# A change to a kernel

A Trainium2 kernel in raw Bass. Each change is traced through the code before it is run; then its result is given, and at the end why.

## The inputs

From the reference program:

~~~python
D_MODEL = 1024
BATCH = 1
SEQ = 1024
DEPTH = 1
MEM_LEN = 256
EPS = 1e-6
NEG = -1e30
MAX_POS_OFFSET = 4096
MLA_HEADS = 4
MLA_NOPE = 64
MLA_ROPE = 32
MLA_V = 64
MLA_Q_RANK = 192
MLA_KV_RANK = 128
MLA_OUT = MLA_HEADS * MLA_V
ROPE_THETA = 10000.0
LRU_WIDTH = 512
LRU_BLOCKS = 8
LRU_BLOCK = LRU_WIDTH // LRU_BLOCKS
CONV_W = 4
LRU_C = 8.0
DIFF_HEADS = 4
DIFF_DK = 32
DIFF_DV = 2 * DIFF_DK
DIFF_QK = DIFF_HEADS * 2 * DIFF_DK
DIFF_OUT = DIFF_HEADS * DIFF_DV
MIX_WIDTH = MLA_OUT + LRU_WIDTH + DIFF_OUT
IN_SPLITS = (
    MLA_Q_RANK,
    MLA_Q_RANK + MLA_KV_RANK,
    MLA_Q_RANK + MLA_KV_RANK + MLA_ROPE,
    MLA_Q_RANK + MLA_KV_RANK + MLA_ROPE + LRU_WIDTH,
    MLA_Q_RANK + MLA_KV_RANK + MLA_ROPE + 2 * LRU_WIDTH,
    MLA_Q_RANK + MLA_KV_RANK + MLA_ROPE + 2 * LRU_WIDTH + DIFF_QK,
    MLA_Q_RANK + MLA_KV_RANK + MLA_ROPE + 2 * LRU_WIDTH + 2 * DIFF_QK,
)
N_BUCKETS = 32
MAX_DIST = 128
CROSS_HEADS = 4
CROSS_DH = D_MODEL // CROSS_HEADS
~~~

The reference program's inputs, by name, type and shape:

~~~text
x: float32 [1, 1024, 1024]
mem: float32 [1, 256, 1024]
positions: int32 [1, 1024]
rel_bias: float32 [32, 4]
norm_mix: float32 [1, 1024]
w_in: float32 [1, 1024, 2144]
mla_q_norm: float32 [1, 192]
mla_w_uq: float32 [1, 192, 384]
mla_kv_norm: float32 [1, 128]
mla_w_ukv: float32 [1, 128, 512]
lru_conv_w: float32 [1, 4, 512]
lru_conv_b: float32 [1, 512]
lru_w_a: float32 [1, 8, 64, 64]
lru_b_a: float32 [1, 8, 64]
lru_w_x: float32 [1, 8, 64, 64]
lru_b_x: float32 [1, 8, 64]
lru_lambda: float32 [1, 512]
diff_lambda: float32 [1, 4, 32]
diff_norm: float32 [1, 64]
out_norm_mla: float32 [1, 256]
out_norm_lru: float32 [1, 512]
w_out: float32 [1, 1024, 1024]
norm_cross: float32 [1, 1024]
norm_mem: float32 [1, 1024]
w_cq: float32 [1, 1024, 1024]
w_ckv: float32 [1, 1024, 2048]
w_co: float32 [1, 1024, 1024]
norm_ffn: float32 [1, 1024]
peer_w_q: float32 [1, 1024, 1024]
peer_keys: float32 [1, 2, 128, 64]
peer_u: float32 [1, 16384, 1024]
peer_v: float32 [1, 16384, 1024]
norm_final: float32 [1024]
~~~

## The kernel

This version passes the check below. Parts that the changes do not touch are left out, as marked.

~~~python
import math
from contextlib import ExitStack
import concourse.bass as bass
import numpy as np
from concourse import mybir
F32 = mybir.dt.float32
I32 = mybir.dt.int32
U32 = mybir.dt.uint32
ALU = mybir.AluOpType
ACT = mybir.ActivationFunctionType
AX_X = mybir.AxisListType.X
P = 128
D = 1024
KT = D // P
SEQ = 1024
NB = SEQ // P
MEM = 256
MT = MEM // P
EPS = 1e-6
NEG = -1e30
MLA_H, NOPE, ROPE, MLA_V = 4, 64, 32, 64
Q_RANK, KV_RANK = 192, 128
MLA_SCALE = 1.0 / math.sqrt(NOPE + ROPE)
ROPE_THETA = 10000.0
LRU_W, LRU_G, CONV_W = 512, 64, 4
LT = LRU_W // P
DIFF_H, DK, DV = 4, 32, 64
# ... lines 28 to 32 left out
HEADS, NKEYS, TOPK = 8, 128, 16
EXPERTS = HEADS * TOPK
HALF = 512
# ... lines 36 to 40 left out
MEM_SLICES = 4 * KT
# ... lines 42 to 47 left out
COL, N_COLS = {}, 0
# ... lines 49 to 221 left out
GATE_LAG = 1
DIAG_LAG = STEP + 2
SUM_LAG = STEP + 5
# ... lines 225 to 229 left out
NEAR = 4
# ... lines 231 to 234 left out
def program(nc, x, wstream, columns, w_uq, w_ukv, w_gates, keys_t, ffn_gain, final_gain, mem, positions, pos_cols,
            rel_bias, diff_lambda, peer_u, peer_v, out):
    with ExitStack() as ctx:
        def sb(name, shape, dt=F32):
            return ctx.enter_context(nc.sbuf_tensor(name, shape, dt))
        def pb(name, cols):
            return ctx.enter_context(nc.psum_tensor(name, [P, cols], F32))
# ... lines 242 to 246 left out
        ident = sb("ident", [P, P])
        ones = sb("ones", [P, P])
# ... lines 249 to 251 left out
        wukv = sb("wukv", [P, 2, MLA_H * NOPE])
        wgate = sb("wgate", [P, 2, LT, P])
        keys = sb("keys", [P, 2 * NKEYS])
        mem_k = sb("mem_k", [P, KT, MEM])
        mem_v = sb("mem_v", [P, MT, D])
        k_mla = sb("k_mla", [NOPE + ROPE, MLA_H, SEQ])
        v_mla = sb("v_mla", [P, NB, MLA_H * MLA_V])
        k_diff = sb("k_diff", [P, 2, SEQ])
# ... lines 260 to 266 stand in the diff
        e1 = sb("e1", [P, D])
        pT = sb("pT", [P, KT, P])
        bias_t = sb("bias_t", [P, 2, SEQ])
# ... lines 270 to 286 left out
        dots = sb("dots", [P, EXPERTS])
# ... lines 288 to 294 left out
        latent_n = feat_a[:, 3 * P:6 * P].rearrange("p (a t) -> p a t", a=3)
# ... lines 296 to 300 left out
        lru_x = e0[:, 0:512].rearrange("p (a t) -> p a t", a=LT)
        lru_a = e0[:, 512:1024].rearrange("p (a t) -> p a t", a=LT)
        lru_t = e1[:, 0:512].rearrange("p (a t) -> p a t", a=LT)
# ... lines 304 to 315 left out
        near = SEQ - P
        curve = [rows[:, 2 * h:2 * h + 2, :].rearrange("p a c -> p (a c)") for h in range(DIFF_H + 1)]
        ahead = rows[:, 13, :]
        away_i, away, by_away = rows[:, 13, 0:1], rows[:, 13, 1:2], rows[:, 13, 2:2 + DIFF_H]
        limits, reached = rows[:, 13, 64:65 + BUCKETS], rows[:, 13, 128:129 + BUCKETS]
# ... lines 321 to 332 stand in the diff
        packed = nc.dram_tensor("packed", (BLOCK_SLICES // 2, P, 2 * HALF), F32, kind="Internal").ap()
        rope_d = nc.dram_tensor("rope_rows", (2, ROPE, SEQ), F32, kind="Internal").ap()
        cols_in, rows_in, pos_in, mem_in = sem("cols_in"), sem("rows_in"), sem("pos_in"), sem("mem_in")
# ... lines 336 to 342 left out
        dve_step, act_step, pool_step = sem("dve_step"), sem("act_step"), sem("pool_step")
        prep_step, out_step, any_step, top_step = (sem(n) for n in ("prep_step", "out_step", "any_step", "top_step"))
        cleared = sem("cleared")
        pre = {n: sem("pre_" + n) for n in
               ("square", "xs", "turned", "memT", "k_out", "v_out", "abs", "exp", "lamsum",
                "lamexp", "rope_arg", "rope_done", "rope_stored", "band", "stored", "flag", "steps", "limits", "on_diag", "curve_ps",
                "curve", "blank", "decays", "spread")}
# ... lines 350 to 353 left out
        proj_out = [sem(f"proj_out{g}") for g in range(5)]
        lat_sq, lat_sum, lat_n = sem("lat_sq"), sem("lat_sum"), sem("lat_n")
        up_q, up_k, up_v, q_swap, q_nope, q_rope, k_rope, kv_out = (sem(n) for n in (
# ... lines 357 to 361 left out
        p_turned, pT_made, pv_ps = sem("p_turned"), sem("pT_made"), sem("pv_ps")
# ... lines 363 to 365 left out
        c_ps, c_max, c_exp, c_norm, c_turned, c_pT, co_ps, co_out = (sem(n) for n in (
# ... lines 367 to 373 left out
        u_used, v_used = sem("u_used"), sem("v_used")
# ... lines 375 to 377 left out
        class Steps:
# ... lines 379 to 382 left out
            def note(self, ins):
                ins.then_inc(self.sem, 1)
                self.n += 1
            def settle(self, eng):
                eng.wait_ge(self.sem, self.origin + self.n)
            def run(self, eng, ins):
                self.note(ins)
                self.settle(eng)
# ... lines 391 to 394 left out
        def bc(ap, shape):
            return ap.broadcast_to(shape)
# ... lines 397 to 425 left out
            def run(self, front, b):
                for name, self.first, self.last in spans():
                    if name in front:
                        if self.bp is not None:
                            self.ahead = iter(self.stops[self.body][name])
                        self.part(0)
                        front[name](b)
                self.to(FRONT_END)
# ... lines 434 to 444 left out
        def ends_block(bp, p, at):
            return p == at and not (isinstance(bp, int) and bp == 0)
# ... lines 447 to 455 stand in the diff
        block = ctx.enter_context(nc.Block())
        @block.sync
        def _(sp):
            def load_pair(i, n):
                ge(sp, w_used, n - 2 * W_RING + 2)
                dst = w_ring[:, slot_of(n), :]
                if n < MEM_SLICES + BLOCK_SLICES:
                    dst, src = dst.rearrange("p (s c) -> p s c", s=2), wstream[i:i + 2].rearrange("s p c -> p s c")
                else:
                    src = packed[(i - MEM_SLICES) // 2]
                sp.dma_start(dst, src).then_inc(w_landed[slot_of(n)], 16)
            def pack(first, last):
                for i in range(first, last):
                    src = wstream[MEM_SLICES + 2 * i:MEM_SLICES + 2 * i + 2].rearrange("s p c -> p s c")
# ... lines 470 to 477 left out
            for t in range(MT):
                sp.dma_start(mem_x[t][:, :], mem[t * P:(t + 1) * P, :]).then_inc(mem_in, 16)
# ... lines 480 to 482 left out
            sp.dma_start(wuq[0:Q_RANK - P, 1, :], w_uq[0:Q_RANK - P, 1, :]).then_inc(consts_in, 16)
            sp.dma_start(wukv[:, :, :], w_ukv).then_inc(consts_in, 16)
            sp.dma_start(wgate[:, :, :, :], w_gates).then_inc(consts_in, 16)
# ... lines 486 to 496 left out
            def store_curves():
                sp.wait_ge(pre["blank"], DIFF_H + 2)
                sp.wait_ge(pre["curve"], DIFF_H)
                for h in range(DIFF_H, -1, -1):
                    sp.dma_start(slanted[h, :, 0:CURVE], curve[h]).then_inc(pre["stored"], 16)
            def store_rows():
# ... lines 503 to 508 left out
                with sp.Else():
                    for reg, value in ((row_at, P), (col_at, 0), (row_step, P), (col_step, 0)):
                        sp.reg_mov(reg, value)
                    with sp.Fori(0, NB) as b:
                        for h in range(DIFF_H + 1):
                            sp.wait_ge(ones_made, 1)
                            sp.wait_ge(pre["band"], b * (DIFF_H + 1) + (h + 1))
                            sp.dma_start(bias_rows[h, bass.ds(b * P + P, P), 0:SEQ], rows[:, h, :]).then_inc(pre["stored"], 16)
# ... lines 517 to 522 left out
            def load_bias(b, h):
                turn = (h + 1) % (DIFF_H + 1)
                at, left = sp.snap(row_at, min_val=0, max_val=SEQ), sp.snap(col_at, min_val=0, max_val=SEQ)
# ... lines 526 to 536 left out
            def load_x(b):
                sp.wait_ge(ones_made, 1)
                ge(sp, bias_used, b * (DIFF_H + 1) - 1)
                sp.dma_start(x_in[:, :], x[bass.ds(b * P, P), :]).then_inc(x_landed, 16)
            def load_rope(b):
# ... lines 542 to 544 left out
                sp.dma_start(rope_t[NOPE:NOPE + ROPE, :, :],
                             rope_d[:, :, bass.ds(b * P, P)].rearrange("c r t -> r c t")).then_inc(rope_landed, 16)
# ... lines 547 to 589 left out
            def load_gain(b):
                sp.wait_ge(ones_made, 1)
                sp.wait_ge(handed, b + 1)
                sp.dma_start(xs[:, :], final_gain.partition_broadcast(P)).then_inc(gain_landed, 16)
# ... lines 594 to 612 left out
        def _(pool):
            pool.memset(ident[:, :], 0.0).then_inc(pool_step, 1)
# ... lines 615 to 628 left out
            pool.memset(curve[DIFF_H][:, 0:SEQ], 0.0).then_inc(pre["blank"], 1)
            for h in range(DIFF_H, -1, -1):
                pool.memset(curve[h][:, SEQ:CURVE], NEG).then_inc(pre["blank"], 1)
            waited = dict.fromkeys((u_used, v_used, v_added, ids_handed, v_ids_handed), 0)
# ... lines 633 to 635 left out
            def gather_u(j):
                wait_next(u_used)
                pool.indirect_dma_start(u_rows[:, j % G_RING, :], None, peer_u,
                                        bass.IndirectOffsetOnAxis(ap=ids_u[:, j:j + 1], axis=0)).then_inc(u_landed[j % G_RING], 16)
            def gather_v(j):
# ... lines 641 to 645 left out
                pool.indirect_dma_start(v_rows[:, j % G_RING, :], None, peer_v,
                                        bass.IndirectOffsetOnAxis(ap=ids[:, j:j + 1], axis=0)).then_inc(v_landed[j % G_RING], 16)
# ... lines 648 to 661 left out
            def bias_of(add, wait, dist, mask, dst, heads):
# ... lines 663 to 677 left out
            with pool.Else():
# ... lines 679 to 692 left out
                pool.wait_ge(pre["steps"], 1)
                pool.wait_ge(pre["curve_ps"], 1)
                pool.iota(ahead.bitcast(I32), [[1, SEQ]], base=0, channel_multiplier=-1).then_inc(ahead_made, 1)
# ... lines 696 to 726 left out
        def _(pe):
            def slice_of(n):
                if n % 2 == 0:
                    pe.wait_ge(w_landed[slot_of(n)], 16 * landings(n))
                return w_ring[:, slot_of(n), n % 2 * HALF:(n % 2 + 1) * HALF]
            def mem_slice(i):
                return slice_of(IN_SLICES + i)
            def block_slice(b, i):
                return slice_of(place(b, i))
# ... lines 736 to 742 stand in the diff
                    pe.wait_ge(pre["xs"], t + 1)
                    for k in range(KT):
                        ins = pe.transpose((ps_sum, ps_s)[t][:, k * P:(k + 1) * P], mem_x[t][:, k * P:(k + 1) * P], ident[:, :])
                    ins.then_inc(pre["turned"], 1)
            def mem_piece(i):
                if i == 0:
                    pe.wait_ge(pre["memT"], 2 * MT)
                if i < 2 * KT:
                    f, half = i // 2, i % 2
# ... lines 752 to 754 left out
                    at = (f // 2) % 2 * HALF + (f % 2) * MEM
# ... lines 756 to 766 left out
                ins.then_inc(w_used, 1)
            def opening(p):
                for i in pieces(p):
# ... lines 770 to 776 stand in the diff
                pe.wait_ge(scaled, b + 1)
                for g in range(2):
                    turn_half(feat_a, g)
# ... lines 780 to 782 left out
            def col_tile(b, i, dst, lhs=hT, second=None):
                for half in range(2):
                    if half and second is not None:
                        pe.wait_ge(hT_made, second)
# ... lines 787 to 791 left out
            def project(b, g, first, n):
                for i in range(n):
# ... lines 794 to 796 left out
                    if i == 0 and g >= 2:
                        pe.wait_ge(proj_out[g - 2], b + 1)
                    dst = ps_p[g % 2][:, i * P:(i + 1) * P]
                    if g < 4:
                        col_tile(b, first + i, dst)
                    else:
                        for half in range(2):
                            w = block_slice(b, 2 * (first + i) + half).rearrange("p (k c) -> p k c", k=4)
                            for k in range(4):
                                kt = 4 * half + k
                                ins = pe.matmul(dst, hT[:, kt, :], w[:, k, :], start=(kt == 0), stop=(kt == KT - 1))
# ... lines 808 to 817 stand in the diff
                for h in range(MLA_H):
                    dst = ps_p[1][:, h * P:(h + 1) * P]
                    pe.matmul(dst, wuq[:, 0, h * P:(h + 1) * P], latent_n[:, 0, :], start=True, stop=False)
                    ins = pe.matmul(dst, wuq[0:64, 1, h * P:(h + 1) * P], latent_n[0:64, 1, :], start=False, stop=True)
                ins.then_inc(up_q, 1)
                pe.wait_ge(proj_out[4], b + 1)
                for h in range(MLA_H):
# ... lines 825 to 849 stand in the diff
                return [(c, min(c + 512, n)) for c in range(0, n, 512)]
            def scores(b, n):
                ge(pe, s_max, 12 * b + n)
                for c0, c1 in key_spans(b):
                    if n < MLA_H:
                        ins = pe.matmul(ps_s[:, c0:c1], q_mla[0:NOPE + ROPE, n, :], k_mla[:, n, c0:c1], start=True, stop=True)
                    else:
                        half = n - MLA_H
# ... lines 858 to 861 left out
            def values(b, m, bank, v, h):
                pe.wait_ge(pT_made, 16 * b + (2 * m + 2))
                for t in range(key_tiles(b)):
                    ins = pe.matmul(bank[:, h * DV:(h + 1) * DV], pT[:, t, :], v[:, t, h * DV:(h + 1) * DV],
                                    start=(t == 0), stop=(t == key_tiles(b) - 1))
                ins.then_inc(pv_ps, 1)
            def mla(b, h):
                if h == 0:
                    pe.wait_ge(q_nope, b + 1)
                    pe.wait_ge(q_rope, b + 1)
                    pe.wait_ge(k_rope, b + 1)
                    pe.wait_ge(kv_out, 2 * b + 2)
                    scores(b, 0)
                scores(b, h + 1)
                pace.part(0.4)
# ... lines 877 to 885 stand in the diff
                if h < DIFF_H - 1:
# ... lines 887 to 902 stand in the diff
                    for kt in range(KT):
                        if kt % 4 == 0:
# ... lines 905 to 910 left out
                        pe.matmul(ps_s[:, n * 512:(n + 1) * 512], lhs[:, kt, :], w, start=(kt == 0), stop=(kt == KT - 1)).then_inc(w_used, 1)
# ... lines 912 to 924 left out
            def cross_scores(b):
                pe.wait_ge(q_out, 4 * b + 2)
                pe.wait_ge(out_added, 4 * b + 2)
                for h in range(CROSS_H):
                    for j in range(2):
                        ins = pe.matmul(ps_s[:, h * MEM:(h + 1) * MEM], feat_q[:, 2 * h + j, :], mem_k[:, 2 * h + j, :],
                                        start=(j == 0), stop=(j == 1))
                ins.then_inc(c_ps, 1)
            def cross_mix(b):
                pace.part(0.3)
# ... lines 935 to 941 stand in the diff
                for f in range(KT):
                    for m in range(MT):
                        ins = pe.matmul(ps_p[f // 4][:, (f % 4) * P:(f % 4 + 1) * P], mem_v[:, m, f * P:(f + 1) * P],
                                        pT[:, 2 * (f // 2) + m, :], start=(m == 0), stop=(m == MT - 1))
# ... lines 946 to 991 left out
            def second_project():
                project(0, 1, 3, 4)
# ... lines 994 to 1000 stand in the diff
                mla(0, 0)
            pace = Pace(add_row, opening, TENSOR_STOPS)
# ... lines 1003 to 1011 left out
        def _(act):
            def copy(dst, src, scale=1.0):
                return act.activation(dst, src, ACT.Copy, scale=scale)
            def square_x(b, n):
# ... lines 1016 to 1019 left out
                act.activation((xs if n else e1)[:, :], (x_next if n else x_in)[:, :], ACT.Square, accum_out=small[:, n:n + 1]).then_inc(squared, 1)
            def square_mem():
                for t in range(MT):
                    act.wait_ge(mem_in, 16 * MT)
                    if t:
                        act.wait_ge(pre["square"], t)
                    act.activation(pT[:, :, :].rearrange("p a b -> p (a b)"), mem_x[t][:, :], ACT.Square,
                                   accum_out=small[:, 122 + t:123 + t]).then_inc(pre["square"], 1)
# ... lines 1028 to 1035 stand in the diff
                act.wait_ge(pre["lamsum"], 1)
                act.activation(lam_t[:, 2:4], lam_t[:, 0:2], ACT.Exp).then_inc(pre["lamexp"], 1)
            def spread_angles():
                act.wait_ge(cols_in, 16)
                at, own = slice(COL["freq"], COL["freq"] + 2), slice(NOPE, NOPE + ROPE)
                for a in (0, 1, 3):
                    copy(cols[a * ROPE:(a + 1) * ROPE, at], cols[own, at]).then_inc(pre["spread"], 1)
# ... lines 1043 to 1051 left out
            def opening(p):
                for i in pieces(p - 1):
# ... lines 1054 to 1059 left out
                    elif i in (3 * KT, 4 * KT):
                        n = i // KT - 3
                        act.wait_ge(w_used, IN_SLICES + 2 * KT + KT * (n + 1))
                        for t in range(MT):
                            copy(mem_v[:, t, n * 512:(n + 1) * 512], ps_sum[:, t * 512:(t + 1) * 512]).then_inc(pre["v_out"], 1)
            def project_0(b):
# ... lines 1066 to 1068 left out
                copy(k_swap[NOPE:NOPE + ROPE, :], ps_p[0][96:128, P:2 * P]).then_inc(proj_out[0], 1)
            def project_1(b):
# ... lines 1071 to 1073 left out
                copy(k_diff[:, :, bass.ds(b * P, P)], ps_p[1][:, 2 * P:4 * P].rearrange("p (a t) -> p a t", a=2)).then_inc(proj_out[1], 1)
            def project_2(b):
                pace.part(1)
                act.wait_ge(w_used, products(b, 22))
                copy(conv_in[:, :, CONV_W - 1:], ps_p[0][:, :].rearrange("p (a t) -> p a t", a=LT)).then_inc(proj_out[2], 1)
            def project_3(b):
# ... lines 1080 to 1082 left out
                act.activation(gelu_g.rearrange("p a t -> p (a t)"), ps_p[1][:, :], ACT.Gelu).then_inc(proj_out[3], 1)
            def project_4(b):
                pace.part(1)
                act.wait_ge(w_used, products(b, 34))
                copy(v_diff[:, bass.ds(b, 1), :].rearrange("p a c -> p (a c)"), ps_p[0][:, 0:2 * P]).then_inc(proj_out[4], 1)
            def mla_up(b):
                act.wait_ge(up_q, b + 1)
                copy(e1[NOPE:NOPE + ROPE, 0:512], ps_p[1][96:128, :]).then_inc(q_swap, 1)
                copy(q_mla[0:NOPE, :, :].rearrange("p a t -> p (a t)"), ps_p[1][0:NOPE, :], MLA_SCALE).then_inc(q_nope, 1)
# ... lines 1092 to 1105 stand in the diff
                for i in range(LT):
                    act.activation(lru_a[:, i, :], lru_t[:, i, :], ACT.Exp, bias=lru_c[:, i:i + 1], scale=lru_c[:, i:i + 1])
                for i in range(LT):
                    ins = act.activation(lru_t[:, i, :], lru_t[:, i, :], ACT.Tanh, bias=lru_c[:, LT + i:LT + i + 1],
# ... lines 1110 to 1113 left out
                act.activation(lru_t.rearrange("p a t -> p (a t)"), lru_t.rearrange("p a t -> p (a t)"), ACT.Sqrt).then_inc(root_out, 1)
            def exp_scores(b, n, buf):
                act.wait_ge(s_max, 12 * b + n + 1)
                keys_n = key_tiles(b) * P
# ... lines 1118 to 1126 stand in the diff
                pace.part(0.4)
                out_pT(b, h)
            def diff(b, h):
                exp_scores(b, 4 + 2 * h, e0)
# ... lines 1131 to 1134 left out
            def queries(b, n):
                for g in range(2):
                    pace.part((g + 1) / 2)
                    act.wait_ge(w_used, products(b, (50, 82)[n] + 8 * (g + 1)))
                    copy(feat_a[:, g * 512:(g + 1) * 512], ps_p[g][:, :], CROSS_SCALE if n == 0 else 1.0).then_inc(q_out, 1)
            def cross_scores(b):
                act.wait_ge(c_max, b + 1)
                for h in range(CROSS_H):
                    ins = act.activation(e0[:, h * MEM:(h + 1) * MEM], ps_s[:, h * MEM:(h + 1) * MEM], ACT.Exp,
                                         bias=small[:, 64 + h:65 + h], scale=small[:, 5:6], accum_out=small[:, 68 + h:69 + h])
                ins.then_inc(c_exp, 1)
            def cross_mix(b):
# ... lines 1147 to 1153 stand in the diff
                    copy(feat_b[:, g * 512:(g + 1) * 512], ps_p[g][:, :]).then_inc(co_out, 1)
            def peer_scores(b):
                act.wait_ge(rooted, b + 1)
                for g in range(2):
                    act.wait_ge(k_ps, 2 * b + g + 1)
                    copy((e0, e1)[g][:, :], ps_s[:, :], small[:, 105:106]).then_inc(k_out, 1)
# ... lines 1160 to 1175 left out
            def position(bp, p):
                if p % STEP == STEP - 1 and p < EXPERTS:
                    s = p // STEP
                    act.wait_ge(u_used, bp * EXPERTS + (G_RING + (s + 1) * STEP))
                    act.activation(acts[:, s * STEP:(s + 1) * STEP], dots[:, s * STEP:(s + 1) * STEP], ACT.Gelu).then_inc(acts_made, 1)
# ... lines 1181 to 1185 left out
                if j is not None and not on_vector(j):
# ... lines 1187 to 1190 left out
                    act.activation(diag[:, n % 4, :], ident[:, :], ACT.Copy, scale=coef[:, j:j + 1]).then_inc(diag_made, 1)
# ... lines 1192 to 1195 left out
            def store_out(bp):
                act.wait_ge(ones_made, 1)
                act.wait_ge(fin_made, bp + 1)
                act.dma_start(out[bass.ds(bp * P, P), :], x_cur[:, :]).then_inc(fin_stored, 16)
# ... lines 1200 to 1225 left out
        def _(dve):
            steps = Steps(dve_step)
            scores_waited, keys_waited, top_waited = (counter(dve, n) for n in ("scores_waited", "keys_waited", "top_waited"))
            def run(ins):
                steps.run(dve, ins)
# ... lines 1231 to 1251 left out
            def first_columns():
                dve.memset(ones[:, :], 1.0).then_inc(ones_made, 1)
# ... lines 1254 to 1256 left out
                dve.tensor_tensor(lam4, col("lam", 0, LT), neg4, ALU.max).then_inc(pre["abs"], 1)
                dve.wait_ge(pre["abs"], 1)
            def buckets():
# ... lines 1260 to 1270 left out
                for h in range(DIFF_H):
                    dve.tensor_scalar(on_diag[:, h, :], ident[:, :], by_away[:, h:h + 1], None, ALU.mult).then_inc(pre["on_diag"], 1)
            def scale_mem():
                for t in range(MT):
# ... lines 1275 to 1277 left out
                    dve.tensor_scalar(mem_x[t][:, :], mem_x[t][:, :], small[:, 125:126], None, ALU.mult).then_inc(pre["xs"], 1)
                    dve.wait_ge(pre["xs"], t + 1)
            def gain_mem():
                for t in range(MT):
                    dve.wait_ge(pre["turned"], t + 1)
                    for g in range(2):
                        dve.tensor_tensor(mem_t[:, 4 * g:4 * g + 4, t * P:(t + 1) * P],
                                          (ps_sum, ps_s)[t][:, g * 512:(g + 1) * 512].rearrange("p (a t) -> p a t", a=4),
                                          bc(col("mem", 4 * g, 4).unsqueeze(2), [P, 4, P]), ALU.mult).then_inc(pre["memT"], 1)
# ... lines 1287 to 1313 left out
            def lambdas():
# ... lines 1315 to 1320 left out
                dve.tensor_tensor(steps_t[:, :], table[:, DIFF_H:], table[:, 0:(BUCKETS - 1) * DIFF_H], ALU.subtract)\
                   .then_inc(pre["steps"], 1)
# ... lines 1323 to 1357 left out
            def next_norm(b):
                scale_x(b)
                pace.part(0.7)
                for g in range(2):
# ... lines 1362 to 1368 stand in the diff
                gain_x(b, n, 1)
                root_x(b, n, (5, 105)[n - 1])
                if n == 2:
                    dve.nop().then_inc(rooted, 1)
            def latents(b):
                dve.wait_ge(proj_out[0], b + 1)
# ... lines 1375 to 1382 stand in the diff
                dve.scalar_tensor_tensor(latent_n[0:64, 1, :], latent[0:64, 1, :], col("qn", 1)[0:64, :], pT[0:64, 5, :],
                                         ALU.mult, ALU.mult)
                dve.scalar_tensor_tensor(latent_n[:, 2, :], latent[:, 2, :], col("kvn"), pT[:, 6, :], ALU.mult, ALU.mult)\
                   .then_inc(lat_n, 1)
            def mla_up(b):
# ... lines 1388 to 1391 left out
                dve.tensor_tensor(k_mla[rr, :, bass.ds(b * P, P)], bc(pT[rr, 3:4, :], [ROPE, MLA_H, P]),
                                  bc(pT[rr, 4:5, :], [ROPE, MLA_H, P]), ALU.add).then_inc(k_rope, 1)
# ... lines 1394 to 1401 left out
                dve.tensor_tensor(q_mla[rr, :, :], straight, swapped, ALU.add).then_inc(q_rope, 1)
            def conv(b):
                dve.wait_ge(proj_out[2], b + 1)
# ... lines 1405 to 1413 left out
            def gates(b):
# ... lines 1415 to 1420 left out
                dve.scalar_tensor_tensor(lru_t, lru_x, 1.0, lru_t, ALU.add, ALU.mult).then_inc(root_in, 1)
# ... lines 1422 to 1428 left out
                steps.note(dve.tensor_copy(h_last[:, :], lru_x[:, :, P - 1]))
                dve.wait_ge(proj_out[3], b + 1)
                run(dve.tensor_tensor(lru_i, lru_x, gelu_g, ALU.mult))
                dve.tensor_tensor(lru_t, lru_i, lru_i, ALU.mult).then_inc(lru_sq, 1)
# ... lines 1433 to 1439 stand in the diff
                ins.then_inc(lru_done, 1)
                dve.wait_ge(lru_done, b + 1)
# ... lines 1442 to 1456 left out
            def diff(b, h):
# ... lines 1458 to 1472 left out
                dve.scalar_tensor_tensor(e0[:, 0:keys_n], e1[:, 0:keys_n], small[:, 74:75], e0[:, 0:keys_n], ALU.mult, ALU.add)\
                   .then_inc(w_done, 1)
            def join(b):
                dve.wait_ge(pv_ps, 8 * b + 8)
# ... lines 1477 to 1485 stand in the diff
                steps.note(dve.tensor_tensor_reduce(xs[:, 256:512], xs[:, 0:256], xs[:, 0:256], 1.0, 0.0, ALU.mult, ALU.add,
                                                    small[:, 84:85]))
                run(dve.tensor_tensor(xs[:, 768:1024], xs[:, 512:768], xs[:, 512:768], ALU.mult))
                run(dve.tensor_reduce(small[:, 85:89], xs[:, 768:1024].rearrange("p (h c) -> p h c", h=DIFF_H), AX_X, ALU.add))
                steps.note(dve.tensor_scalar(small[:, 90:91], small[:, 84:85], 1.0 / (MLA_H * MLA_V), EPS, ALU.mult, ALU.add))
                run(dve.tensor_scalar(small[:, 91:95], small[:, 85:89], 1.0 / DV, EPS, ALU.mult, ALU.add))
                rsqrt(small[:, 95:100], small[:, 90:95], small[:, 100:105])
                dve.tensor_scalar(xs[:, 0:256], xs[:, 0:256], small[:, 95:96], None, ALU.mult)
                o = xs[:, 512:768].rearrange("p (h c) -> p h c", h=DIFF_H)
# ... lines 1495 to 1501 stand in the diff
            def add_out(b, first, norm):
                for n in range(2):
# ... lines 1504 to 1508 left out
                    dve.tensor_tensor(x_next[:, n * 512:(n + 1) * 512], x_next[:, n * 512:(n + 1) * 512],
                                      ps_s[:, n * 512:(n + 1) * 512], ALU.add).then_inc(out_added, 1)
# ... lines 1511 to 1537 left out
            def top(b, g):
                pace.part(0.2)
                wait_more(dve, k_out, keys_waited, 1)
                at = range(8 * g, 8 * g + 8)
                top16([top_v[:, a, :] for a in at], [top_i[:, a, :] for a in at],
                      [(e0, e1)[g][:, k * NKEYS:(k + 1) * NKEYS] for k in range(8)], 0.2, 1.0)
            def choose(b, g):
# ... lines 1545 to 1552 left out
                for i0, i1, n in ((0, NEAR, TOPK), (NEAR, TOPK, NEAR)):
                    at, shape = NEAR * i0 * (TOPK // NEAR), [P, 4, i1 - i0, n]
# ... lines 1555 to 1561 left out
                if g:
                    dve.tensor_tensor(g3, best_v[:, :, :], bc(best_v[:, :, 0:1], [P, HEADS, TOPK]), ALU.subtract).then_inc(g_arg, 1)
# ... lines 1564 to 1595 left out
            def hand_ids(b):
                if isinstance(b, int) and b == 0:
                    dve.wait_ge(consts_in, 96)
                dve.wait_ge(u_used, b * EXPERTS + G_RING)
# ... lines 1600 to 1608 left out
            def hand_x(b):
                ge(dve, fin_stored, 16 * b)
                dve.tensor_copy(x_cur[:, :], x_next[:, :]).then_inc(x_handed, 1)
# ... lines 1612 to 1620 left out
            for h in range(4):
                front[f"mla_{h}"] = lambda b, h=h: mla(b, h)
                front[f"diff_{h}"] = lambda b, h=h: diff(b, h)
# ... lines 1624 to 1630 stand in the diff
                if ends_block(bp, p, SUM_AT):
                    sum_out(bp - 1)
                    hand_last_ids(bp)
# ... lines 1634 to 1639 left out
                at, j = row_of(bp, p, SUM_LAG)
                if j is not None and on_vector(j):
                    dve.wait_ge(v_landed[j % G_RING], at * (16 * EXPERTS // G_RING) + 16 * (j // G_RING + 1))
                    dve.wait_ge(v_added, at * (EXPERTS // SHARE) + (j + G_RING) // SHARE)
                    dve.wait_ge(coef_made, at * STEPS + (j // STEP + 1))
                    dve.scalar_tensor_tensor(x_cur[:, :], v_rows[:, j % G_RING, :], coef[:, j:j + 1], x_cur[:, :], ALU.mult, ALU.add)\
                       .then_inc(v_added, 1)
                at, last = row_of(bp, p, GATE_LAG + 1)
                if last is not None and last % STEP == STEP - 1:
                    s = last // STEP
                    dve.wait_ge(acts_made, at * STEPS + s + 1)
                    if s == 0:
                        dve.wait_ge(g_handed, at + 1)
# ... lines 1653 to 1656 left out
            def sum_out(bp):
                dve.wait_ge(v_used, bp * SUM_ROWS + (SUM_ROWS + SUM_SLOTS))
                dve.wait_ge(v_added, bp * (EXPERTS // SHARE) + (EXPERTS + G_RING) // SHARE)
                dve.tensor_tensor(x_cur[:, :], x_cur[:, :], ps_sum[:, :], ALU.add).then_inc(fin_sum, 1)
# ... lines 1661 to 1668 left out
            dve.nop().then_inc(u_used, G_RING)
# ... lines 1670 to 1700 left out
def kernel(x, mem, positions, rel_bias, norm_mix, w_in, mla_q_norm, mla_w_uq, mla_kv_norm, mla_w_ukv, lru_conv_w, lru_conv_b,
# ... lines 1702 to 1714 left out
    at = np.cumsum([0, Q_RANK, KV_RANK, ROPE, LRU_W, LRU_W, 256, 256, 256])
# ... lines 1716 to 1751 left out
    ins = {
        "x": A(x)[0], "wstream": wstream, "columns": columns, "w_uq": w_uq, "w_ukv": w_ukv, "w_gates": w_gates, "keys_t": keys_t,
        "ffn_gain": A(norm_ffn)[0], "final_gain": A(norm_final), "mem": A(mem)[0], "positions": A(positions)[0],
        "pos_cols": A(positions)[0].reshape(NB, P).T,
        "rel_bias": A(rel_bias).reshape(-1), "diff_lambda": A(diff_lambda)[0].reshape(-1), "peer_u": A(peer_u)[0],
        "peer_v": A(peer_v)[0],
    }
    ins = {k: np.ascontiguousarray(v) for k, v in ins.items()}
# ... lines 1760 to 1765 left out
~~~

## The check

Each version is built for the chip and then run in the instruction-level simulator with its race detector on. The run must end, and the outputs must be finite and agree with the reference within bounds. A version can fail by a data race, a semaphore race, a deadlock, NaN or inf, wrong values, a read of memory that it has not written, or a refusal by the build. The simulator fills memory that was never written with NaN and refuses most reads of bytes that still belong to an earlier tile.

## Change 1, to the kernel above

~~~diff
--- before.py
+++ after.py
@@ -260,7 +260,6 @@
         v_diff = sb("v_diff", [P, NB, DIFF_H * DV])
         x_next = sb("x_next", [P, D])
         x_cur = sb("x_cur", [P, D])
-        h_cur = sb("h_cur", [P, D])
         xs = sb("xs", [P, D])
         hT = sb("hT", [P, KT, P])
         e0 = sb("e0", [P, D])
@@ -321,12 +320,14 @@
         counted = rows[:, 13, 5 + DIFF_H:6 + DIFF_H + BUCKETS // 2]
         inside, picked = rows[:, 13, 192:192 + BUCKETS], rows[:, 13, 256:256 + BUCKETS * DIFF_H]
         on_diag = rows[:, 13, 512:1024].rearrange("p (h c) -> p h c", h=DIFF_H)
-        mem_x = (x_cur, h_cur)
+        mem_x = (x_cur, xs)
         angle, turns, cosines, sines = (rows[:, 10, i * 256:(i + 1) * 256] for i in range(4))
         ps_sum = pb("ps_sum", D)
         ps_p = [pb("ps_p0", 512), pb("ps_p1", 512)]
         ps_s = pb("ps_s", D)
-        ps_t = [pb("ps_t0", 512), pb("ps_t1", 512)]
+        h_cur = pb("h_cur", D)
+        ps_lat, ps_up = ps_p[0][:, 2 * P:4 * P], ps_s[:, 0:MLA_H * MLA_V]
+        mla_o, diff_o = ps_p[0][:, 0:256], ps_p[0][:, 256:512]
         bias_d = nc.dram_tensor("bias_rows", (DIFF_H + 1, (SEQ + P) * PITCH), F32, kind="Internal").ap()
         bias_rows = bias_d.rearrange("h (r c) -> h r c", c=PITCH)
         slanted = bias_d[:, 1:1 + P * (PITCH + 1)].rearrange("h (p c) -> h p c", c=PITCH + 1)
@@ -447,9 +448,11 @@
         wide = [NB]
         def key_tiles(b):
             return 2 if isinstance(b, int) and b == 0 else wide[0]
-        def tile_halves(b):
+        def turn_groups(b):
             n = key_tiles(b)
-            return [(0, (n + 1) // 2), ((n + 1) // 2, n)]
+            half = (n + 1) // 2 if n <= 4 else 4
+            second = ps_p[1][:, 256:] if n <= 4 else ps_s[:, 6 * P:] if n <= 6 else ps_p[1][:, :]
+            return [(0, half, ps_p[1][:, :]), (half, n, second)]
         def wait_more(eng, semaphore, waited, n):
             eng.wait_ge(semaphore, eng.snap(waited) + n)
             eng.reg_add(waited, waited, n)
@@ -736,7 +739,7 @@
             def curves():
                 pe.wait_ge(pre["on_diag"], DIFF_H)
                 for h in range(DIFF_H):
-                    ins = pe.matmul(ps_t[1][:, h * P:(h + 1) * P], ones[:, :], on_diag[:, h, :], start=True, stop=True)
+                    ins = pe.matmul(h_cur[:, h * P:(h + 1) * P], ones[:, :], on_diag[:, h, :], start=True, stop=True)
                 ins.then_inc(pre["curve_ps"], 1)
             def turn_mem():
                 for t in range(MT):
@@ -770,7 +773,7 @@
                     mem_piece(i)
             def turn_half(src, g):
                 for k in range(4):
-                    ins = pe.transpose(ps_t[g][:, k * P:(k + 1) * P], src[:, (4 * g + k) * P:(4 * g + k + 1) * P], ident[:, :])
+                    ins = pe.transpose(ps_p[g][:, k * P:(k + 1) * P], src[:, (4 * g + k) * P:(4 * g + k + 1) * P], ident[:, :])
                 ins.then_inc(turned, 1)
             def turn_scaled(b):
                 pace.part(0.6)
@@ -808,10 +811,11 @@
                             ins.then_inc(w_used, 1)
             def latents(b):
                 pe.wait_ge(lat_sq, b + 1)
+                pe.wait_ge(proj_out[2], b + 1)
                 sq = pT
-                pe.matmul(ps_t[0][:, 0:P], ones[:, :], sq[:, 0, :], start=True, stop=False)
-                pe.matmul(ps_t[0][:, 0:P], ones[0:64, :], sq[0:64, 1, :], start=False, stop=True)
-                pe.matmul(ps_t[0][:, P:2 * P], ones[:, :], sq[:, 2, :], start=True, stop=True).then_inc(lat_sum, 1)
+                pe.matmul(ps_lat[:, 0:P], ones[:, :], sq[:, 0, :], start=True, stop=False)
+                pe.matmul(ps_lat[:, 0:P], ones[0:64, :], sq[0:64, 1, :], start=False, stop=True)
+                pe.matmul(ps_lat[:, P:2 * P], ones[:, :], sq[:, 2, :], start=True, stop=True).then_inc(lat_sum, 1)
             def mla_up(b):
                 pe.wait_ge(lat_n, b + 1)
                 pe.wait_ge(proj_out[3], b + 1)
@@ -825,25 +829,28 @@
                     ins = pe.matmul(ps_p[0][0:NOPE, h * P:(h + 1) * P], wukv[:, 0, h * NOPE:(h + 1) * NOPE], latent_n[:, 2, :],
                                     start=True, stop=True)
                 ins.then_inc(up_k, 1)
-                pe.matmul(ps_t[1][:, 0:MLA_H * MLA_V], latent_n[:, 2, :], wukv[:, 1, :], start=True, stop=True).then_inc(up_v, 1)
+                pe.matmul(ps_up, latent_n[:, 2, :], wukv[:, 1, :], start=True, stop=True).then_inc(up_v, 1)
             def gates(b):
                 pace.part(0.1)
                 pe.wait_ge(conv_done, b + 1)
                 pe.wait_ge(kv_out, 2 * b + 2)
+                pe.wait_ge(q_rope, b + 1)
                 for a in range(2):
                     for i in range(LT):
-                        ins = pe.matmul(ps_t[a][:, i * P:(i + 1) * P], wgate[:, a, i, :], lru_x[:, i, :], start=True, stop=True)
+                        ins = pe.matmul(ps_p[a][:, i * P:(i + 1) * P], wgate[:, a, i, :], lru_x[:, i, :], start=True, stop=True)
                     ins.then_inc(gate_ps, 1)
             def recur(b):
                 pace.part(0.5)
                 pe.wait_ge(lru_sq, b + 1)
                 for i in range(LT):
-                    ins = pe.matmul(ps_t[0][:, 0:P], ones[:, :], lru_t[:, i, :], start=(i == 0), stop=(i == LT - 1))
+                    ins = pe.matmul(ps_p[0][:, 0:P], ones[:, :], lru_t[:, i, :], start=(i == 0), stop=(i == LT - 1))
                 ins.then_inc(lru_sum, 1)
-            def turn_p(b, src):
-                for g, (t0, t1) in enumerate(tile_halves(b)):
+            def turn_p(b, m, src):
+                for g, (t0, t1, bank) in enumerate(turn_groups(b)):
+                    if g and key_tiles(b) > 6:
+                        pe.wait_ge(pT_made, 16 * b + (2 * m + 1))
                     for t in range(t0, t1):
-                        ins = pe.transpose(ps_t[g][:, (t - t0) * P:(t - t0 + 1) * P], src[:, t * P:(t + 1) * P], ident[:, :])
+                        ins = pe.transpose(bank[:, (t - t0) * P:(t - t0 + 1) * P], src[:, t * P:(t + 1) * P], ident[:, :])
                     ins.then_inc(p_turned, 1)
             def key_spans(b):
                 n = key_tiles(b) * P
@@ -877,9 +884,9 @@
                 if h == 0:
                     pe.wait_ge(lru_done, b + 1)
                 pe.wait_ge(s_exp, 12 * b + h + 1)
-                turn_p(b, (e0, e1)[h % 2])
+                turn_p(b, h, (e0, e1)[h % 2])
                 pace.part(0.8)
-                values(b, h, ps_p[0], v_mla, h)
+                values(b, h, mla_o, v_mla, h)
             def diff(b, h):
                 scores(b, 5 + 2 * h)
                 pace.part(0.3)
@@ -887,16 +894,16 @@
                     scores(b, 6 + 2 * h)
                 pace.part(0.6)
                 pe.wait_ge(w_done, 4 * b + h + 1)
-                turn_p(b, e0)
+                turn_p(b, MLA_H + h, e0)
                 pace.part(0.85)
-                values(b, MLA_H + h, ps_p[1], v_diff, h)
+                values(b, MLA_H + h, diff_o, v_diff, h)
             def join(b):
                 pace.part(0.9)
                 pe.wait_ge(y_made, b + 1)
                 for k in range(2):
-                    pe.transpose(ps_t[0][:, k * P:(k + 1) * P], xs[:, k * P:(k + 1) * P], ident[:, :])
+                    pe.transpose(ps_p[1][:, k * P:(k + 1) * P], xs[:, k * P:(k + 1) * P], ident[:, :])
                 for k in range(2):
-                    ins = pe.transpose(ps_t[0][:, (2 + k) * P:(3 + k) * P], xs[:, 512 + k * P:512 + (k + 1) * P], ident[:, :])
+                    ins = pe.transpose(ps_p[1][:, (2 + k) * P:(3 + k) * P], xs[:, 512 + k * P:512 + (k + 1) * P], ident[:, :])
                 ins.then_inc(y_turned, 1)
             def row_product(b, first, lhs, norm, made, count):
                 for n in range(2):
@@ -935,7 +942,7 @@
                 pe.wait_ge(c_norm, b + 1)
                 for g in range(2):
                     for k in range(4):
-                        ins = pe.transpose(ps_t[g][:, k * P:(k + 1) * P], e0[:, (4 * g + k) * P:(4 * g + k + 1) * P], ident[:, :])
+                        ins = pe.transpose(ps_p[g][:, k * P:(k + 1) * P], e0[:, (4 * g + k) * P:(4 * g + k + 1) * P], ident[:, :])
                     ins.then_inc(c_turned, 1)
                 pace.part(0.6)
                 pe.wait_ge(c_pT, 2 * b + 2)
@@ -994,7 +1001,6 @@
                 turn_mem()
             def first_up():
                 pe.wait_ge(consts_in, 96)
-                pe.wait_ge(pre["curve"], DIFF_H)
                 mla_up(0)
             def first_mla():
                 pe.wait_ge(cleared, 6)
@@ -1028,8 +1034,8 @@
             def out_curves():
                 act.wait_ge(pre["curve_ps"], 1)
                 for h in range(DIFF_H):
-                    copy(curve[h][:, 0:near], bc(ps_t[1][:, h * P:h * P + 1], [P, near]))
-                    copy(curve[h][:, near:SEQ], ps_t[1][:, h * P:(h + 1) * P]).then_inc(pre["curve"], 1)
+                    copy(curve[h][:, 0:near], bc(h_cur[:, h * P:h * P + 1], [P, near]))
+                    copy(curve[h][:, near:SEQ], h_cur[:, h * P:(h + 1) * P]).then_inc(pre["curve"], 1)
             def early_exps():
                 act.wait_ge(pre["abs"], 1)
                 act.activation(small[:, 12:12 + LT], small[:, 8:8 + LT], ACT.Exp, scale=-1.0).then_inc(pre["exp"], 1)
@@ -1092,14 +1098,14 @@
                 act.wait_ge(up_k, b + 1)
                 copy(k_mla[0:NOPE, :, bass.ds(b * P, P)], ps_p[0][0:NOPE, :].rearrange("p (a t) -> p a t", a=MLA_H)).then_inc(kv_out, 1)
                 act.wait_ge(up_v, b + 1)
-                copy(v_mla[:, bass.ds(b, 1), :].rearrange("p a c -> p (a c)"), ps_t[1][:, 0:MLA_H * MLA_V]).then_inc(kv_out, 1)
+                copy(v_mla[:, bass.ds(b, 1), :].rearrange("p a c -> p (a c)"), ps_up).then_inc(kv_out, 1)
             def gates(b):
                 pace.part(0.1)
                 act.wait_ge(q_rope, b + 1)
                 for a, dst in ((0, lru_t), (1, lru_i)):
                     act.wait_ge(gate_ps, 2 * b + a + 1)
                     for i in range(LT):
-                        ins = act.activation(dst[:, i, :], ps_t[a][:, i * P:(i + 1) * P], ACT.Tanh,
+                        ins = act.activation(dst[:, i, :], ps_p[a][:, i * P:(i + 1) * P], ACT.Tanh,
                                              bias=gates_c[:, a * LT + i:a * LT + i + 1], scale=0.5)
                     ins.then_inc(gate_out, 1)
                 act.wait_ge(gate_out, 2 * b + 2)
@@ -1118,9 +1124,9 @@
                 act.activation(buf[:, 0:keys_n], buf[:, 0:keys_n], ACT.Exp, bias=small[:, 32 + n:33 + n],
                                accum_out=small[:, 48 + n:49 + n]).then_inc(s_exp, 1)
             def out_pT(b, m):
-                for g, (t0, t1) in enumerate(tile_halves(b)):
+                for g, (t0, t1, bank) in enumerate(turn_groups(b)):
                     act.wait_ge(p_turned, 16 * b + (2 * m + g + 1))
-                    copy(pT[:, t0:t1, :].rearrange("p a t -> p (a t)"), ps_t[g][:, 0:(t1 - t0) * P]).then_inc(pT_made, 1)
+                    copy(pT[:, t0:t1, :].rearrange("p a t -> p (a t)"), bank[:, 0:(t1 - t0) * P]).then_inc(pT_made, 1)
             def mla(b, h):
                 for n in ((0, 1), (2,), (3,), ())[h]:
                     exp_scores(b, n, (e0, e1)[n % 2])
@@ -1147,7 +1153,7 @@
                 pace.part(0.6)
                 for g in range(2):
                     act.wait_ge(c_turned, 2 * b + g + 1)
-                    copy(pT[:, 4 * g:4 * g + 4, :].rearrange("p a t -> p (a t)"), ps_t[g][:, :]).then_inc(c_pT, 1)
+                    copy(pT[:, 4 * g:4 * g + 4, :].rearrange("p a t -> p (a t)"), ps_p[g][:, :]).then_inc(c_pT, 1)
                 pace.part(1)
                 for g in range(2):
                     act.wait_ge(co_ps, 2 * b + g + 1)
@@ -1362,7 +1368,7 @@
                     gain_x(b, 0, g)
             def gain_x(b, n, g):
                 dve.wait_ge(turned, 6 * b + 2 * n + g + 1)
-                dve.tensor_tensor((hT, pT, hT)[n][:, 4 * g:4 * g + 4, :], ps_t[g][:, :].rearrange("p (a t) -> p a t", a=4),
+                dve.tensor_tensor((hT, pT, hT)[n][:, 4 * g:4 * g + 4, :], ps_p[g][:, :].rearrange("p (a t) -> p a t", a=4),
                                   bc(col(("mix", "cross", "ffn")[n], 4 * g, 4).unsqueeze(2), [P, 4, P]), ALU.mult).then_inc(hT_made, 1)
             def norm(b, n):
                 pace.part(0.3)
@@ -1375,8 +1381,8 @@
                 dve.tensor_tensor(pT[:, 0:3, :], latent, latent, ALU.mult).then_inc(lat_sq, 1)
                 pace.part(0.7)
                 dve.wait_ge(lat_sum, b + 1)
-                steps.note(dve.tensor_scalar(pT[:, 3, :], ps_t[0][:, 0:P], 1.0 / Q_RANK, EPS, ALU.mult, ALU.add))
-                run(dve.tensor_scalar(pT[:, 4, :], ps_t[0][:, P:2 * P], 1.0 / KV_RANK, EPS, ALU.mult, ALU.add))
+                steps.note(dve.tensor_scalar(pT[:, 3, :], ps_lat[:, 0:P], 1.0 / Q_RANK, EPS, ALU.mult, ALU.add))
+                run(dve.tensor_scalar(pT[:, 4, :], ps_lat[:, P:2 * P], 1.0 / KV_RANK, EPS, ALU.mult, ALU.add))
                 flat = pT[:, :, :].rearrange("p a t -> p (a t)")
                 rsqrt(flat[:, 5 * P:7 * P], flat[:, 3 * P:5 * P], flat[:, 0:2 * P])
                 dve.scalar_tensor_tensor(latent_n[:, 0, :], latent[:, 0, :], col("qn", 0), pT[:, 5, :], ALU.mult, ALU.mult)
@@ -1433,7 +1439,7 @@
             def recur(b):
                 pace.part(0.8)
                 dve.wait_ge(lru_sum, b + 1)
-                run(dve.tensor_scalar(lru_a[:, 0, :], ps_t[0][:, 0:P], 1.0 / LRU_W, EPS, ALU.mult, ALU.add))
+                run(dve.tensor_scalar(lru_a[:, 0, :], ps_p[0][:, 0:P], 1.0 / LRU_W, EPS, ALU.mult, ALU.add))
                 rsqrt(lru_a[:, 1, :], lru_a[:, 0, :], lru_a[:, 2, :])
                 for i in range(LT):
                     ins = dve.scalar_tensor_tensor(hT[:, 2 + i, :], lru_i[:, i, :], col("yn", 2 + i), lru_a[:, 1, :], ALU.mult, ALU.mult)
@@ -1477,9 +1483,9 @@
                 firsts = small[:, 52:60].rearrange("p (h c) -> p h c", c=2)
                 steps.note(dve.reciprocal(small[:, 76:80], small[:, 48:52]))
                 run(dve.reciprocal(small[:, 122:126], firsts[:, :, 0]))
-                for n, bank, at in ((0, ps_p[0], 76), (512, ps_p[1], 122)):
+                for n, bank, at in ((0, mla_o, 76), (512, diff_o, 122)):
                     ins = dve.tensor_tensor(xs[:, n:n + 256].rearrange("p (h c) -> p h c", c=DV),
-                                            bank[:, 0:256].rearrange("p (h c) -> p h c", c=DV),
+                                            bank.rearrange("p (h c) -> p h c", c=DV),
                                             bc(small[:, at:at + 4].unsqueeze(2), [P, DIFF_H, DV]), ALU.mult)
                     steps.note(ins)
                 steps.settle(dve)
@@ -1495,7 +1501,7 @@
                 dve.tensor_tensor(o, o, bc(small[:, 96:100].unsqueeze(2), [P, DIFF_H, DV]), ALU.mult).then_inc(y_made, 1)
                 pace.part(0.9)
                 dve.wait_ge(y_turned, b + 1)
-                t = ps_t[0][:, :].rearrange("p (a t) -> p a t", a=4)
+                t = ps_p[1][:, :].rearrange("p (a t) -> p a t", a=4)
                 dve.tensor_tensor(hT[:, 0:2, :], t[:, 0:2, :], bc(col("yn", 0, 2).unsqueeze(2), [P, 2, P]), ALU.mult)
                 dve.scalar_tensor_tensor(hT[:, 6:8, :], t[:, 2:4, :], 1.0 - LAM_INIT, bc(col("yn", 6, 2).unsqueeze(2), [P, 2, P]),
                                          ALU.mult, ALU.mult).then_inc(yT_made, 1)
@@ -1624,7 +1630,7 @@
             def multiply_row(bp, p):
                 dve.wait_ge(u_landed[p % G_RING], bp * (16 * EXPERTS // G_RING) + 16 * (p // G_RING + 1))
                 row = u_rows[:, p % G_RING, :]
-                dve.tensor_tensor_reduce(row, row, h_cur[:, :], 1.0, 0.0, ALU.mult, ALU.add, dots[:, p:p + 1]).then_inc(u_used, 1)
+                dve.tensor_tensor_reduce(row, h_cur[:, :], row, 1.0, 0.0, ALU.mult, ALU.add, dots[:, p:p + 1]).then_inc(u_used, 1)
             def position(bp, p):
                 if p < EXPERTS:
                     multiply_row(bp, p)
~~~

### Trace

1. The hunks in order.
 - Buffers: `h_cur` leaves SBUF. `mem_x` becomes `(x_cur, xs)`. `ps_t` goes and `h_cur` takes PSUM with 1024 columns. `ps_lat` = `ps_p[0]` columns 256:512, `ps_up` = `ps_s` columns 0:256, `mla_o`/`diff_o` = the two halves of `ps_p[0]`.
 - `turn_groups` replaces `tile_halves` and names a bank slice per group.
 - PE: `curves` writes `h_cur`; `turn_half` writes `ps_p[g]`; `latents` writes `ps_lat` with a new wait on `proj_out[2]`; up_v writes `ps_up`; `gates` writes `ps_p[a]` with a new wait on `q_rope`; `recur` writes `ps_p[0]`; `turn_p` takes `m` and gets a conditional `pT_made` wait; `values` writes `mla_o`/`diff_o`; `join` writes `ps_p[1]`; `cross_mix` writes `ps_p[g]`; `first_up` loses its wait on `pre["curve"]`.
 - ACT and DVE: readers follow the new names.
 - `multiply_row` swaps its inputs, so `h_cur` is in0.

2. PSUM space. Before: `ps_sum` 2 banks, `ps_p` 2, `ps_s` 2, `ps_t` 2, eight in all. After: 2 + 2 + 2 + 2 for `h_cur`. This equals the eight banks of a partition, so it fits; SBUF shrinks by 4 KiB.

3. Is `multiply_row` legal? `dve.tensor_tensor_reduce(row, h_cur[:, :], row, ...)` has one PSUM input and one SBUF input, F32. The Trainium skill (PSUM) allows VectorE one PSUM tensor input. The writer of the `h_cur` that `multiply_row` reads is in lines left out, so its engine cannot be checked.

4. `xs` as memory tile 1. SP loads it, ACT squares it into `pT`, DVE scales it in place, and PE transposes it after `pre["xs"]`. The squares of x in `square_x` use `e1` at n = 0, and `turn_scaled` reads `feat_a`. The first printed writes of `xs` outside this are in `join` and at n = 1. DVE's `gain_mem` waits `pre["turned"], t + 1`; its place in DVE order is left out, but PE reaches `turn_mem()` in `second_project`, well before `join(0)`. No fault is shown.

5. `first_up` without `pre["curve"]`. That wait protected `ps_t[1]` from up_v. The curves now sit in `h_cur` and up_v writes `ps_s`, so the reason for the wait is gone. `ps_s` also holds the turned memory tile 1, read by `gain_mem`; `mla_up` waits `lat_n` from DVE, which covers it if `gain_mem` precedes `latents` there. That order is left out.

6. `ps_up` in a later block, b = 3. ACT's last printed reads of `ps_s` for block 2 are in `peer_scores`; PE waits `proj_out[3], b + 1` from the same FIFO engine before `mla_up`. Afterwards `mla` waits `kv_out, 2 * b + 2` = 8 before `scores(b, 0)`, which comes after ACT's read of `ps_up`. This closes.

7. `gates` and `recur`. `ps_p[0]` was last read by the first `kv_out` copy and `ps_p[1]` by the q copies and DVE's q rotation. PE waits `kv_out` 2b+2 and the added `q_rope` b+1. `recur` waits `lru_sq`, which follows `gate_out`. `mla` at h = 0 waits `lru_done` before it turns into `ps_p[1]` and writes `mla_o`. These are ordered.

8. Does a `start=True` in `diff_o` harm `mla_o`? Each head's group runs to its stop before the next begins, and `first_mm` clears bits, not data. DVE reads both halves only after `pv_ps` 8b+8. No partial sum is open, so the values survive.

9. `turn_half`, `cross_mix` and `join` in `ps_p`. `gain_x` for g = 0 gates the first half of `col_tile` and `second` gates the second half, so `ps_p[0]` is read before a projection overwrites it. In `cross_mix` PE waits `c_pT` 2b+2 before it writes products into the same banks. `join` writes `ps_p[1]` after `y_made`, while DVE has finished with `ps_p[0]`. All close.

10. `turn_p` for b = 0, m = 0. `key_tiles` is 2, so half = 1 and the groups are (0, 1, `ps_p[1][:, :]`) and (1, 2, `ps_p[1][:, 256:]`). PE transposes tile 0 into columns 0:128 and increments `p_turned` to 1. The condition `if g and key_tiles(b) > 6` is false, so PE goes straight on to tile 1, columns 256:384. ACT passes `p_turned, 16 * b + (2 * m + g + 1)` = 1 and copies columns 0:128. Is that copy ordered with PE's second transpose? No wait lies between them. The bytes differ, but both lie in the one 2 KiB bank of `ps_p[1]` and in all four quadrants.

11. Before the change the two groups were `ps_t[0]` and `ps_t[1]`, different banks, so the overlap was harmless. The Trainium skill (PSUM) states that a TensorE write and a ScalarE read of one bank and quadrant collide even at disjoint columns, with wrong data or an error. So disjoint columns do not close the question. The race stands at each of the eight turns of block 0.

12. The other sizes. n = 3 or 4: the same bank, no wait. n = 5 or 6: the second group goes to `ps_s[:, 6*P:]`, bank 1 of `ps_s`, where the next head's scores occupy columns 512:768; `turn_p` waits on no reader of those scores, though the lines that read them are left out. n = 7 or 8: the added wait `pT_made, 16 * b + (2 * m + 1)` is met by ACT's first copy, which needs only the first group's `p_turned`. That case neither hangs nor overlaps.

13. `ps_lat` against project 4. `project(b, 4, ...)` writes `ps_p[0]` columns 0:256 after `proj_out[2]` only, while `latents` writes columns 256:512 after the same `proj_out[2]`. If `latents` is issued first, DVE's two `tensor_scalar` reads of `ps_lat` have no printed order with project 4's matmuls. If it is issued second, ACT's `v_diff` copy of columns 0:256 has no printed order with the latent matmuls, since `proj_out[4]` is waited for only later, in `mla_up`. The order is in left-out lines; either way one bank is shared without a printed wait. A hang would need `latents` issued ahead of project 2, which no printed line shows.

14. Weighing. Buffer lifetimes by byte, operand legality, bank count and the `pT_made` handshake close on the printed lines. At least two places put two engines on one PSUM bank with no printed order: the latent sums beside project 4, met first in a block, and the two small turn groups in `ps_p[1]`. The forecast is a PSUM bank conflict, reported as a data race. The remaining doubt is whether the detector compares banks or only bytes; by bytes alone these accesses are disjoint and the version would probably pass.

Verdict before the run: it fails with a data race (chance of passing: 38 in 100).

### Result

The version failed with a data race.

~~~text
PsumBankConflict: PSUM bank conflict (core 0): PE WRITE(ps_p0) and the earlier DVE READ(ps_p0) both use PSUM bank 2, partitions 0-31, and nothing orders them: the earlier instruction is DVE instruction #91 and engine PE is only synchronized with DVE instructions through #89.
Prior Instruction I-22857 : DVE TensorScalarPtr out=[dt.float32@pT_set+512:[[1024, 128], [1, 128]]] in=[dt.float32@ps_p0_set+384:[[512, 128], [1, 128]], 0.0078125, 0.000001] op0=AluOpType.mult reverse0=False op1=AluOpType.add reverse1=False apply_transpose=False is_tensor_scalar_addr=False is_scalar_tensor_tensor=False is_tensor_tensor_scan=False negate_second_output=False  update:S[dve_step]++1
Current Instruction I-10901 :  PE Matmult wait:S[w_landed3]>=64 out=[dt.float32@ps_p0_set:[[512, 128], [1, 128]]] in=[dt.float32@w_ring_set+3072:[[4096, 128], [1, 128]], dt.float32@hT_set:[[1024, 128], [1, 128]]] start_tensor_calc=True stop_tensor_calc=False tile_size=(128, 128) tile_position=(0, 0) 
~~~

## Trying a fix

Step 13 found it: DVE #91 reads `ps_lat` at `ps_p0`+384 (scale 0.0078125) beside project 4's matmul; PE knows DVE through #89. The sums need another bank: `ps_s`, ordered by `lat_sq` and `proj_out[2]`. Steps 10 and 12 name the same slip in `turn_groups`; mended too.

~~~diff
--- before.py
+++ after.py
@@ -327,5 +327,5 @@
         ps_s = pb("ps_s", D)
         h_cur = pb("h_cur", D)
-        ps_lat, ps_up = ps_p[0][:, 2 * P:4 * P], ps_s[:, 0:MLA_H * MLA_V]
+        ps_lat, ps_up = ps_s[:, 2 * P:4 * P], ps_s[:, 0:MLA_H * MLA_V]
         mla_o, diff_o = ps_p[0][:, 0:256], ps_p[0][:, 256:512]
         bias_d = nc.dram_tensor("bias_rows", (DIFF_H + 1, (SEQ + P) * PITCH), F32, kind="Internal").ap()
@@ -452,5 +452,5 @@
             n = key_tiles(b)
             half = (n + 1) // 2 if n <= 4 else 4
-            second = ps_p[1][:, 256:] if n <= 4 else ps_s[:, 6 * P:] if n <= 6 else ps_p[1][:, :]
+            second = ps_p[1][:, 256:] if n <= 4 else ps_p[1][:, :]
             return [(0, half, ps_p[1][:, :]), (half, n, second)]
         def wait_more(eng, semaphore, waited, n):
@@ -848,5 +848,5 @@
             def turn_p(b, m, src):
                 for g, (t0, t1, bank) in enumerate(turn_groups(b)):
-                    if g and key_tiles(b) > 6:
+                    if g and key_tiles(b) > 4:
                         pe.wait_ge(pT_made, 16 * b + (2 * m + 1))
                     for t in range(t0, t1):
@@ -1126,5 +1126,5 @@
             def out_pT(b, m):
                 for g, (t0, t1, bank) in enumerate(turn_groups(b)):
-                    act.wait_ge(p_turned, 16 * b + (2 * m + g + 1))
+                    act.wait_ge(p_turned, 16 * b + (2 * m + (g + 1 if key_tiles(b) > 4 else 2)))
                     copy(pT[:, t0:t1, :].rearrange("p a t -> p (a t)"), bank[:, 0:(t1 - t0) * P]).then_inc(pT_made, 1)
             def mla(b, h):
~~~

Project 4 no longer shares a bank with the latent sums, and `up_v` already waits for `lat_n`. Up to four tiles, ACT copies only after both groups are turned; above four, PE turns the second group after the first copy. No counts or space change. The risk is an order in left-out lines: `gain_mem` likely precedes `latents` on DVE, and a further bank conflict may have been hidden. Chance of passing: 77 in 100.

The patched version passed the check.

The run bears out the patch as a whole in the simulator; it was not run on a chip. The bank move cures the reported fault. The `turn_groups` hunks, not proven alone, order the sharing of `ps_p[1]` up to four tiles, move the second group of five or six tiles out of `ps_s`, and give up the overlap of ACT's first copy with PE's second group up to six tiles. The message's `w_ring` and `hT` operands fit project 4's printed matmul; the order of the PE blocks, and that `gain_mem` precedes `latents`, rest on left-out lines.

## Why change 1 failed

The rule is in both the message and the Trainium skill (PSUM): two engines in one bank and 32-partition quadrant must be ordered, disjoint columns included. Before the change, the latent sums in `ps_t[0]` were in another bank than project 4's output, so the missing wait did no harm. An overlap on a chip raises `PSUM_COLLISION` and mostly gives the reader wrong data (not run).

The trace in hindsight. Step 13 decided it. It left open which PE block comes first; the message shows the latents first, likely in block 0, and that the checker compares banks, the doubt in step 14.

Step 12 is false in a detail: for "n = 5 or 6" it gives "columns 512:768"; n = 5 ends at 640.

The second fault, steps 10 and 11, was not reported by any run. The patched version lacks it: for n up to 4 ACT waits until both groups are turned. For 5 and 6 the second group sits in `ps_p[1]` behind the widened `pT_made` wait, which also removes step 12's doubt about `ps_s`.

Steps 3, 4, 5 and 12 rested partly on left-out lines, so step 14 claims too much where it says that buffer lifetimes and operand legality "close on the printed lines".

To carry over. When a change puts two PSUM results into one bank, check that the accesses of any two engines to the same bank and 32-partition quadrant are ordered, since disjoint columns do not separate them.
